# A change to a kernel

A Trainium2 kernel in raw Bass. Each change is traced through the code before it is run; then its result is given, and at the end why.

## The inputs

From the reference program:

~~~python
D_MODEL = 1024
BATCH = 1
SEQ = 512
DEPTH = 2
DEC_BATCH = 8
DEC_SEQ = 4
PAST_LEN = 4096
PAGE_SIZE = 128
N_EVEN = (DEPTH + 1) // 2
N_ODD = DEPTH // 2
N_VMIX = max(N_ODD - 1, 0)
MIX_A = D_MODEL // 2
H_A = 4
DV_A = MIX_A // H_A
DK_A = DV_A // 2
KA_DIM = H_A * DK_A
GK_RANK = 16
GK_NORM = 16.0
MIX_B = D_MODEL - MIX_A
H_B = 4
DV_B = MIX_B // H_B
N_B = 128
KB_DIM = H_B * N_B
SPLIT_SIZES = (KA_DIM, KA_DIM, MIX_A, MIX_A, GK_RANK, KB_DIM, KB_DIM, MIX_B, MIX_B)
IN_EVEN = sum(SPLIT_SIZES)
CHUNK = 64
LB_FLOOR = 1e-20
N_C = 64
H_C = D_MODEL // N_C
D_DECAY_LORA = 64
D_AAA_LORA = 64
D_MV_LORA = 32
D_GATE_LORA = 128
FFN_DIM = -(-8 * D_MODEL // (3 * 256)) * 256
PLE_DIM = 256
RMS_EPS = 1e-6
GN_EPS = 64e-5
kernel_name = 'gla_hgrn2_rwkv7_hybrid_step'
~~~

The reference program's inputs, by name, type and shape:

~~~text
x_prompt: float32 [1, 512, 1024]
x_sample: float32 [8, 4, 1024]
p_prompt: float32 [2, 1, 512, 256]
p_sample: float32 [2, 8, 4, 256]
state_gla: float32 [1, 8, 4, 64, 128]
state_hgrn: float32 [1, 8, 4, 128, 128]
state_rwkv: float32 [1, 8, 16, 64, 64]
state_shift: float32 [1, 8, 1024]
norm_mix: float32 [2, 1024]
norm_ffn: float32 [2, 1024]
norm_ple: float32 [2, 1024]
norm_final: float32 [1024]
w_in_even: float32 [1, 1024, 3600]
w_gk2: float32 [1, 16, 256]
b_gk: float32 [1, 256]
gla_norm: float32 [1, 128]
hgrn_gamma: float32 [1, 512]
hgrn_norm: float32 [1, 128]
w_out_even: float32 [1, 1024, 1024]
rw_mu: float32 [1, 6, 1024]
rw_wr: float32 [1, 1024, 1024]
rw_wk: float32 [1, 1024, 1024]
rw_wv: float32 [1, 1024, 1024]
rw_wo: float32 [1, 1024, 1024]
rw_w0: float32 [1, 1024]
rw_w1: float32 [1, 1024, 64]
rw_w2: float32 [1, 64, 1024]
rw_a0: float32 [1, 1024]
rw_a1: float32 [1, 1024, 64]
rw_a2: float32 [1, 64, 1024]
rw_v0: float32 [0, 1024]
rw_v1: float32 [0, 1024, 32]
rw_v2: float32 [0, 32, 1024]
rw_g1: float32 [1, 1024, 128]
rw_g2: float32 [1, 128, 1024]
rw_kk: float32 [1, 1024]
rw_ka: float32 [1, 1024]
rw_rk: float32 [1, 16, 64]
rw_lnw: float32 [1, 1024]
rw_lnb: float32 [1, 1024]
w_ffn_gate: float32 [2, 1024, 2816]
w_ffn_up: float32 [2, 1024, 2816]
w_ffn_down: float32 [2, 2816, 1024]
w_ple: float32 [2, 256, 1024]
w_ple_gate: float32 [2, 1024, 1024]
~~~

## The kernel

This version passes the check below. Parts that the changes do not touch are left out, as marked.

~~~python
from contextlib import ExitStack
import numpy as np
import concourse.bass as bass
from concourse import mybir
F32 = mybir.dt.float32
F32R = mybir.dt.float32r
ACT = mybir.ActivationFunctionType
ALU = mybir.AluOpType
ds = bass.ds
P = 128
D = 1024
KT = D // P
TP = 512
NB, ST = 8, 4
TS = NB * ST
T = TP + TS
TH = T // 2
# ... lines 18 to 21 left out
HA, DKA, HB, NBK, DV = 4, 64, 4, 128, 128
# ... lines 23 to 28 left out
HC, NC = 16, 64
CO = 32
NCO = T // CO
# ... lines 32 to 35 left out
    def done(self, step):
        self.n += 1
        assert (self.name, step) not in self.seen, (self.name, step)
        self.seen[self.name, step] = self.n
        return self.sem, 1
# ... lines 41 to 44 left out
    def at(self, step):
        if self.known is not None:
            return self.sem, self.known[self.name, step]
        return self.sem, 1
# ... lines 49 to 51 left out
VCOL = {}
# ... lines 53 to 55 left out
        VCOL[_name] = (_half, _at, _rows)
# ... lines 57 to 99 left out
def trunk(nc, a, o, known, seen, stop=99):
    ctx = ExitStack()
    with ctx:
# ... lines 103 to 112 left out
        hT = sb("hT", [P, KT, T])
        xs_byte = (nc.sbuf_base + 31) // 32 * 32
        xs = sb("x_split", [P, 2 * KT * T], F32R)
        xh = xs[:, 0:KT * T].rearrange("p (k t) -> p k t", k=KT)
        xl = xs[:, KT * T:2 * KT * T].rearrange("p (k t) -> p k t", k=KT)
# ... lines 118 to 120 left out
        ident = sb("ident", [P, P])
        ones = sb("ones", [P, P])
        vec = sb("vectors", [P, 2, P])
        eps = sb("epsilons", [P, 3])
        eps_rms, eps_gn, bias17 = eps[:, 0:1], eps[:, 1:2], eps[:, 2:3]
        tab = sb("tables", [P, TABC])
        MIXC = 30016
        mix_byte = (nc.sbuf_base + 31) // 32 * 32
        mix = sb("mix", [P, MIXC])
        ps = ctx.enter_context(nc.psum_tensor("ps", [P, 8, 512], F32))
        def col(name, i=0):
            half, at, _ = VCOL[name]
            return vec[:, half, at + i:at + i + 1]
# ... lines 134 to 136 left out
        mm_ok = [sem("productA"), sem("productB")]
        bank_free = [sem("banksA_read"), sem("banksB_read")]
# ... lines 139 to 178 left out
        used = {}
# ... lines 180 to 185 left out
        def each(eng, n, name, body, first=0):
# ... lines 187 to 194 left out
        def sp_stage(sp, name):
            n, units = stages[name]
            def load(i):
                for s, (w, c, step, row, kt, _) in enumerate(units):
# ... lines 199 to 201 left out
                    src = w[row:row + kt * P, :].rearrange("(k p) n -> p k n", p=P)
# ... lines 203 to 210 left out
        def act_head(act, name, s, i):
# ... lines 212 to 215 left out
        def dve_rest(dve, name, s, i):
# ... lines 217 to 220 left out
        def ahead(split, eng, name, s, i, last):
            if not last:
                split(eng, name, s, i + 1)
                return
            at = order.index(name) + 1
            while at < len(order) and len(stages[order[at]][1]) <= s:
                at += 1
            if at < len(order):
                split(eng, order[at], s, 0)
        def token_halves(name):
            return (slice(0, TP // 2), slice(TP // 2, T)) if name in ("rw_r", "rw_v") else (slice(0, TH), slice(TH, T))
        def unit_products(pe, name, i, s, ready=None, freed=False, between=None):
            _, _, _, _, kt, (uh, ul) = stages[name][1][s]
            use = used[name][s] + i
            pe.wait_ge(head_ok[s], use + 1)
            pe.wait_ge(rest_ok[s], use + 1)
            pe.wait_ge(bank_free[s], use)
            for k in range(kt):
                if ready is not None:
                    ready(pe, k)
                for w, x, first in ((wh, uh, True), (wh, ul, False), (wl, uh, False)):
                    for h, half in enumerate(token_halves(name)):
                        mm = pe.matmul(ps[:, 2 * s + h, 0:half.stop - half.start], w[:, s, k * P:(k + 1) * P],
                                       x[:, k, half], start=first and k == 0, stop=k == kt - 1 and w is wl)
                if freed and k < kt - 1:
                    mm.then_inc(x_free, 1)
                if between is not None and k == kt // 2:
                    between()
            mm.then_inc(mm_ok[s], 1)
        def pe_stage(pe, name, ready=None, freed=False):
# ... lines 251 to 254 left out
            first = 0
            if ready is not None:
                for s in range(len(units)):
                    unit_products(pe, name, 0, s, ready if s == 0 else None, freed and n == 1)
                first = 1
            each(pe, n, name, products, first)
        def out2(s):
            return ps[:, 2 * s:2 * s + 2, 0:TH]
        def two(ap):
            return ap.rearrange("p (h t) -> p h t", h=2)
        def cols(at, *shape):
            n = int(np.prod(shape))
            ap = mix[:, at:at + n]
            if len(shape) == 2:
                return ap.rearrange("p (a b) -> p a b", a=shape[0])
            if len(shape) == 3:
                return ap.rearrange("p (a b c) -> p a b c", a=shape[0], b=shape[1])
            return ap
        xtok = cols(0, 5, D)
        vrow = cols(5 * D, 2, P)
        gate = cols(8 * T, KT, T)
# ... lines 276 to 298 left out
        vx = alias[:, 2816:4864].rearrange("p (a b v) -> p a b v", a=2, b=NB)
# ... lines 300 to 364 left out
            dve.tensor_copy(vec[:, 1, 0:104], ps[:, 7, 0:104]).then_inc(*E0.dve.done("vec"))
# ... lines 366 to 374 left out
        def clear_sum(dve, n):
            dve.memset(n.sum, 0.0).then_inc(sum_ok, 1)
        def square(act, n, s, t):
            act.wait_ge(sum_ok, t + n.sums)
            act.activation(n.sq[:, s, :], hT[:, ds(t, 1), :].rearrange("p one t -> p (one t)"),
                           ACT.Square).then_inc(sq_ok, 1)
        def add_squares(dve, n, s, t):
            dve.wait_ge(sq_ok, t + (n.squares + 1))
            dve.wait_ge(sum_ok, t + (n.sums + 1))
            dve.tensor_tensor(n.sum, n.sum, n.sq[:, s, :], ALU.add).then_inc(sum_ok, 1)
# ... lines 385 to 470 left out
        def pe_even_in(pe):
            for u, (name, i, s, last) in enumerate(even_units):
                between = (lambda: value_rows(pe, u - 1)) if u - 1 in value_tile else None
# ... lines 474 to 685 left out
        def masked(dve, j):
            h = jobs[j][1]
            b0 = 4
# ... lines 689 to 735 left out
        def pe_scores(pe, j):
            kt, h = jobs[j]
            _, r0, dk = rows(h)
            b0 = 4
# ... lines 740 to 767 left out
        def key_rows_even(pe, j):
            b0 = 4 + 2 * (j % 2)
# ... lines 770 to 899 left out
        def act_chunks(act):
            for j in range(KTILES):
                b0 = 4 + 2 * (j % 2)
# ... lines 903 to 931 left out
            for kt in range(KTILES):
                if kt < 2:
                    dst = o["gla_prompt"][0, 0][2 * kt:2 * kt + 2].rearrange("h k v -> (h k) v")
                else:
                    dst = o["hgrn_prompt"][0, 0][kt - 2]
                act.dma_start(dst, state[NCE % 3][:, kt, :]).then_inc(prompt_out, 16)
            act.wait_ge(*E5.pe.at("ms"))
            act.activation(rstd_s, ps[:, 0, 8 * TS:16 * TS].rearrange("p (h t) -> p h t", h=8), ACT.Ln, bias=eps_rms,
                           scale=1.0 / DV).then_inc(*E5.act.done("ms"))
            for first in (0, 4):
                for h in range(first, first + 4):
                    act.wait_ge(*E5.pe.at(f"m{h}"))
                    act.activation(factor[:, h, :], ps[:, 3 + 4 * (h % 2), 0:TP], ACT.Ln, bias=eps_rms,
                                   scale=1.0 / DV).then_inc(*E5.act.done(f"m{h}"))
# ... lines 946 to 951 left out
        def dve_chunks(dve):
            for c in range(NCE):
                for kt in range(KTILES):
                    src = ps[:, kv_bank(c, kt), (kt % 4) * DV:(kt % 4 + 1) * DV]
# ... lines 956 to 1054 left out
        def add_stage(name, ready, norm=None):
            n, units = stages[name]
            def pe_part(pe):
                pe_stage(pe, name, ready)
            def act_part(act):
                def body(i, last):
                    for s in range(2):
                        act.wait_ge(mm_ok[s], used[name][s] + i + 1)
                        ahead(act_head, act, name, s, i, last)
                        if norm is not None:
                            act.wait_ge(bank_free[s], used[name][s] + i + 1)
                            square(act, norm, s, 2 * i + s)
                each(act, n, name, body)
            def dve_part(dve):
                if norm is not None:
                    clear_sum(dve, norm)
                def body(i, last):
                    for s in range(2):
                        dve.wait_ge(mm_ok[s], used[name][s] + i + 1)
                        h = hT[:, ds(2 * i + s, 1), :].rearrange("p one (h t) -> p (one h) t", h=2)
                        dve.tensor_tensor(h, h, out2(s), ALU.add).then_inc(bank_free[s], 1)
                        ahead(dve_rest, dve, name, s, i, last)
                        if norm is not None:
                            add_squares(dve, norm, s, 2 * i + s)
                each(dve, n, name, body)
            return pe_part, act_part, dve_part
# ... lines 1081 to 1095 left out
        norm_f1 = Norm("ffn1", lambda k: col("norm_ffn", 8 + k), "up10", 3, at=21760)
# ... lines 1097 to 1102 left out
        def tail_of(i):
# ... lines 1104 to 1116 left out
            def pe_in(pe):
                pe.wait_ge(*S.dma.at("p"))
                for tt in range(5):
                    n = P if tt < 4 else TS
                    bank = 4 + tt if tt < 2 else 6 + tt % 2
# ... lines 1122 to 1127 left out
            def dve_in(dve):
                for tt in range(5):
                    n = P if tt < 4 else TS
                    bank = 4 + tt if tt < 2 else 6 + tt % 2
# ... lines 1132 to 1261 left out
        O2 = Section("odd_quads")
        O3 = Section("odd_gate")
        kb = mix[:, 0:8704].rearrange("p (i n b s t) -> p i b n s t", i=KT // 2, n=NCO, b=2, s=2)
        keys_of = lambda t: kb[:, t // 2, t % 2]
        qrF = mix[:, 8704:17408].rearrange("p (i s t) -> p i s t", i=KT, s=2)
# ... lines 1267 to 1269 left out
        v_sample = mix[:, 21504:21760].rearrange("p (i t) -> p i t", i=KT)
        v_of = lambda t: v_prompt[:, t // 2, t % 2]
        xn = cols(21760, KT, T)
        hs = mix[:, 0:8704].rearrange("p (i n b v) -> p i b n v", i=KT // 2, n=NCO, b=2)[:, :, :, 0:NB, :]
# ... lines 1274 to 1276 left out
        gs = cols(SC0 + 6 * T, T)
        omka = mix[:, SC0 + 7 * T:SC0 + 7 * T + KT]
        shT = mix[:, SC0 + 7 * T + 8:SC0 + 7 * T + 88]
        hst = mix[:, SC0:SC0 + 512].rearrange("p (i v) -> p i v", i=KT)
        rb_ = mix[:, SC0 + 512:SC0 + 1536].rearrange("p (g i v) -> p g i v", g=2, i=KT)
        lio = mix[:, SC0 + 1536:SC0 + 1536 + 1024]
# ... lines 1283 to 1294 left out
        s16 = tab[0:HC, 0:T]
        same = tab[:, 544:672]
# ... lines 1297 to 1299 left out
        batO = tab[:, 1088:1096]
# ... lines 1301 to 1311 left out
        def act_mix2(act):
# ... lines 1313 to 1318 left out
            for i in range(KT):
                act.wait_ge(*O0.pe.at(f"w2{i}"))
                b0 = 2 * (i % 2)
# ... lines 1322 to 1368 left out
        def pe_mix(pe):
# ... lines 1370 to 1384 left out
            for i in range(KT):
                b0 = 2 * (i % 2)
# ... lines 1387 to 1538 left out
        def dve_k(dve):
            for i, s, t, last in units_of("rw_k"):
                if t == KT - 1:
                    dve_x(dve, "rw_g1")
                dve.wait_ge(mm_ok[s], used["rw_k"][s] + i + 1)
# ... lines 1544 to 1549 left out
                dve.tensor_scalar(chunked(t2), keys_of(t)[:, :, 0, :], col("rw_ka", t), omka[:, t:t + 1], ALU.mult,
                                  ALU.add).then_inc(*O1.dve.done(f"f{t}"))
                dve.wait_ge(*O1.dve.at(f"f{t}"))
                dve.wait_ge(*O1.act.at(f"k{t}"))
                dve.tensor_tensor(two(t2), two(t2), out2(s), ALU.mult).then_inc(*O1.dve.done(f"kp{t}"))
                dve.wait_ge(*O1.dve.at(f"kp{t}"))
                dve.sem_inc(bank_free[s], 1)
# ... lines 1557 to 1575 left out
            dve.tensor_scalar(two(n16), ps[0:HC, 4:6, 0:TH], 1e-24, None, ALU.max).then_inc(*O1.dve.done("n16"))
            dve.tensor_copy(two(s16), ps[0:HC, 6:8, 0:TH]).then_inc(*O1.dve.done("s16"))
        def act_g1(act):
            for i, s, t, last in units_of("rw_g1"):
                act.wait_ge(mm_ok[s], used["rw_g1"][s] + i + 1)
                ahead(act_head, act, "rw_g1", s, i, last)
                act.activation(two(gs), out2(s), ACT.Sigmoid).then_inc(bank_free[s], 1)
        def dve_v(dve):
            for i, s, t, last in units_of("rw_v"):
                dve.wait_ge(mm_ok[s], used["rw_v"][s] + i + 1)
# ... lines 1586 to 1590 left out
                dve.tensor_copy(v_sample[:, t, :], ps[:, 2 * s + 1, TP // 2:T - TP // 2]).then_inc(bank_free[s], 1)
# ... lines 1592 to 1615 left out
        QUADS = TP // P
        slot_in = [sem("state_in_even"), sem("state_in_odd")]
        slot_out = [sem("state_out_even"), sem("state_out_odd")]
        id32 = mix[:, SC0 + 3072:SC0 + 3072 + CO]
        g2, spread = mix[:, 21760:21760 + D], mix[0:HC, 21760 + D:21760 + 2 * D]
# ... lines 1621 to 1631 left out
        vus = [quad[:, 0:2048].rearrange("p (j i g v) -> p j i g v", j=4, i=4, g=2),
# ... lines 1633 to 1638 left out
        kb_sample = mix[:, 24320:24832].rearrange("p (i b c) -> p i b c", i=KT // 2, b=2)
# ... lines 1640 to 1665 left out
        def pe_prepare(pe, q):
            if q == 0:
                for s in range(2):
                    pe.wait_ge(bank_free[s], used["rw_o"][s])
# ... lines 1670 to 1728 left out
        def act_prepare(act, q):
            last = (len(chunks_of(q)) - 1) // 2
            for kind, x, by, bank in parts_of(q):
# ... lines 1732 to 1735 left out
                elif by == "act":
                    act.wait_ge(*O2.pe.at(name))
                    if kind == "vt":
                        act.activation(vus[q % 2][:, x, :, :, :], ps[:, bank, :].rearrange("p (i g v) -> p i g v", i=4, g=2),
                                       ACT.Copy).then_inc(*O2.act.done(name))
                    elif kind == "kt":
                        dst = kb_pairs[:, :, 4 * q + x, :] if q < QUADS else kb_sample.rearrange("p i b c -> p i (b c)")
                        act.activation(dst, ps[:, bank, :].rearrange("p (i c) -> p i c", i=KT // 2), ACT.Copy).then_inc(
                            *O2.act.done(name))
                    elif kind == "P":
                        w = 128 * len(chunks_of(q))
                        act.activation(pp[:, 0:w], ps[:, bank, 0:w], ACT.Copy).then_inc(*O2.act.done(name))
                    else:
                        act.activation(hs[:, :, :, x, :], ps[:, bank, :].rearrange("p (i b v) -> p i b v", i=4, b=2),
                                       ACT.Copy).then_inc(*O2.act.done(name))
                yield
        def scores_to(eng, q, p):
            nb = 4 * len(chunks_of(q))
            for g in range(2):
                r = 64 * p + 32 * g
                dst = aT[r:r + 32, 0:32 * nb].rearrange("p (n t) -> p n t", t=CO)
                src = scs[q % 2][64 * p + 32:64 * p + 64, g, 0:nb, 0:CO]
# ... lines 1758 to 1762 left out
        def dve_prepare(dve, q):
# ... lines 1764 to 1774 left out
            for kind, x, by, bank in parts_of(q):
                if by == "dve":
                    name = part_name(q, kind, x)
                    dve.wait_ge(*O2.pe.at(name))
                    if kind == "sc":
# ... lines 1780 to 1785 left out
                        if x == last:
# ... lines 1787 to 1793 left out
                            dve.tensor_tensor(blocks(xTq, q), id32.unsqueeze(1).to_broadcast([P, nb, CO]),
                                              blocks(bT, q), ALU.subtract).then_inc(*O2.dve.done(f"X{q}1"))
                            next_level(dve, q, 2)
                    elif kind == "vt":
                        dve.tensor_copy(vus[q % 2][:, x, :, :, :],
                                        ps[:, bank, :].rearrange("p (i g v) -> p i g v", i=4, g=2)).then_inc(
                            *O2.dve.done(name))
                    elif kind == "X":
                        dve.tensor_tensor(xTq[:, 0:32 * nb], xTq[:, 0:32 * nb], ps[:, bank, 0:32 * nb],
                                          ALU.subtract).then_inc(*O2.dve.done(name))
                        if x < level_count(q):
                            next_level(dve, q, x + 1)
                    elif kind == "st":
                        dve.tensor_copy(hs[:, :, :, x, :], ps[:, bank, :].rearrange("p (i b v) -> p i b v", i=4, b=2)).then_inc(
# ... lines 1808 to 1814 left out
        def next_level(dve, q, level):
# ... lines 1816 to 1818 left out
            dve.tensor_tensor(blocks(bT, q), blocks(aT, q),
                              lvO[:, level - 1, :].unsqueeze(1).to_broadcast([P, w // CO, CO]), ALU.mult).then_inc(
# ... lines 1821 to 1824 left out
        def pe_chunk(pe, q, j, preparation):
# ... lines 1826 to 1865 left out
            mm.then_inc(*O2.pe.done(f"U{n}"))
            go_on(preparation, 1)
            pe.wait_ge(*O2.act.at(f"U{n}"))
            pe.wait_ge(*O2.dve.at(f"U{n}"))
# ... lines 1870 to 1876 left out
            if not sample:
                for i, p, g in places:
                    r, c = slice(64 * p, 64 * p + 64), g ^ p
                    mm = pe.matmul(ps[64 * c:64 * c + 64, 5 + p, i * NC:(i + 1) * NC], key_rows(q, j, i, c)[r],
# ... lines 1881 to 1883 left out
        def act_chunks_odd(act, q, preparation):
            vu = vus[q % 2]
            for j in chunks_of(q):
                n = 4 * q + j
                act.wait_ge(*O2.pe.at(f"R{n}"))
                act.activation(rb_, ps[:, 2, 0:256].rearrange("p (i v) -> p i v", i=4), ACT.Copy).then_inc(
                    *O2.act.done(f"R{n}"))
                go_on(preparation, 2)
                act.wait_ge(*O2.pe.at(f"U{n}"))
                act.activation(vu[32:64, j, :, :, :].rearrange("p i g v -> p g i v"),
                               ps[32:64, 3:5, 0:256].rearrange("p g (i v) -> p g i v", i=4), ACT.Copy,
                               scale=-1.0).then_inc(*O2.act.done(f"U{n}"))
                go_on(preparation, 1)
                act.wait_ge(*O2.pe.at(f"o{n}"))
                if q < QUADS:
                    act.wait_ge(*O2.dve.at(f"h{n}"))
                act.activation(qrF[:, :, 0, CO * n:CO * n + CO].rearrange("p (i b) t -> p b i t", b=2), out_sum,
                               ACT.Copy).then_inc(*O2.act.done(f"o{n}"))
                go_on(preparation, 2)
        def dve_chunks_odd(dve, q, preparation):
            vu = vus[q % 2]
            for j in chunks_of(q):
                n = 4 * q + j
                go_on(preparation, 2)
                dve.wait_ge(*O2.pe.at(f"U{n}"))
                dve.tensor_scalar(vu[96:128, j, :, :, :].rearrange("p i g v -> p g i v"),
                                  ps[96:128, 3:5, 0:256].rearrange("p g (i v) -> p g i v", i=4), -1.0, None,
                                  ALU.mult).then_inc(*O2.dve.done(f"U{n}"))
                go_on(preparation, 1)
                if q == QUADS:
                    continue
                dve.wait_ge(*O2.pe.at(f"o{n}"))
                if n > 0:
                    dve.tensor_tensor(hst_b, hst_b, state_sum, ALU.add).then_inc(*O2.dve.done(f"h{n}"))
                else:
                    dve.tensor_copy(hst_b, state_sum).then_inc(*O2.dve.done(f"h{n}"))
                dve.wait_ge(*O2.dve.at(f"h{n}"))
                by4 = hst.rearrange("p (s i) v -> p s i v", s=2)
                dve.tensor_tensor(by4, by4, wc[:, :, :, n:n + 1].to_broadcast([P, 2, 4, NC]), ALU.mult).then_inc(
                    *O2.dve.done(f"H{n}"))
                go_on(preparation, 2)
        def pool_states(pool):
            pool.wait_ge(*O1.pe.at("sps"))
            pool.wait_ge(*O1.dve.at("s16"))
            for b in range(NB):
                if b >= 2:
                    pool.wait_ge(*O2.pe.at(f"st{b - 2}"))
# ... lines 1931 to 1980 stand in the diff
            dve.tensor_tensor(h, h, ps[:, new_bank(i), :].rearrange("p (b v) -> p b v", b=NB), ALU.add).then_inc(
                *O2.dve.done(f"na{i}"))
# ... lines 1983 to 2136 stand in the diff
        odd_late = [dict(gpsimd=pool_states)]
        def all_quads(eng, prepare, chunks):
            go_on(prepare(eng, 0), len(parts_of(0)))
            for q in range(QUADS + 1):
                preparation = prepare(eng, q + 1) if q < QUADS else iter(())
                chunks(eng, q, preparation)
                go_on(preparation, len(parts_of(QUADS - 1)))
        def pe_chunks_odd(pe, q, preparation):
            for j in chunks_of(q):
                pe_chunk(pe, q, j, preparation)
        odd_late += [dict(tensor=lambda e: all_quads(e, pe_prepare, pe_chunks_odd),
# ... lines 2148 to 2157 stand in the diff
        todo = [
            dict(sync=lambda e: [sp_stage(e, n) for n in order[:order.index("rw_r")]]),
            dict(vector=first_counts),
            dict(tensor=pe_embed, scalar=act_embed, vector=dve_embed),
            dict(scalar=lambda e: [act_head(e, "f_b", s, 0) for s in range(2)],
                 vector=lambda e: [dve_rest(e, "f_b", s, 0) for s in range(2)]),
            norm_part(norm0),
            dict(tensor=pe_even_in, scalar=act_even_in, vector=dve_even_in, gpsimd=pool_scores),
            dict(tensor=pe_chunks, scalar=act_chunks, vector=dve_chunks, gpsimd=pool_chunks),
            dict(scalar=act_gate, vector=dve_gate),
            dict(tensor=out_even[0], scalar=out_even[1], vector=out_even[2]),
            dict(scalar=act_hgrn_out),
        ] + tail_parts[0] + [
            dict(sync=lambda e: [sp_stage(e, n) for n in order[order.index("rw_r"):order.index("rw_o") + 1]]),
        ] + odd_parts + odd_late + [
            dict(sync=lambda e: [sp_stage(e, n) for n in order[order.index("rw_o") + 1:]]),
        ] + tail_parts[1] + [
            norm_part(norm_y), dict(tensor=pe_final, scalar=act_final, gpsimd=pool_final),
        ]
        todo = todo[:stop]
        with nc.Block() as block:
            @block.sync
            def _(sp):
                for part in todo:
                    if "sync" in part:
                        part["sync"](sp)
            @block.tensor
            def _(pe):
                for part in todo:
                    if "tensor" in part:
                        part["tensor"](pe)
            @block.scalar
            def _(act):
                for part in todo:
                    if "scalar" in part:
                        part["scalar"](act)
            @block.vector
            def _(dve):
                for part in todo:
# ... lines 2197 to 2203 left out
_INS = ["x_prompt", "x_sample", "p_prompt", "p_sample", "state_gla", "state_hgrn", "state_rwkv", "state_shift",
        "norm_mix", "norm_ffn", "norm_ple", "norm_final", "w_in_even", "w_gk2", "b_gk", "gla_norm", "hgrn_gamma",
        "hgrn_norm", "w_out_even", "rw_mu", "rw_wr", "rw_wk", "rw_wv", "rw_wo", "rw_w0", "rw_w1", "rw_w2", "rw_a0",
        "rw_a1", "rw_a2", "rw_g1", "rw_g2", "rw_kk", "rw_ka", "rw_rk", "rw_lnw", "rw_lnb", "w_ffn_gate", "w_ffn_up",
        "w_ffn_down", "w_ple", "w_ple_gate"]
_OUTS = [("y_prompt", (1, TP, D)), ("y_sample", (NB, ST, D)), ("gla_prompt", (1, 1, HA, DKA, DV)),
# ... lines 2210 to 2233 left out
~~~

## The check

Each version is built for the chip and then run in the instruction-level simulator with its race detector on. The run must end, and the outputs must be finite and agree with the reference within bounds. A version can fail by a data race, a semaphore race, a deadlock, NaN or inf, wrong values, a read of memory that it has not written, or a refusal by the build. The simulator fills memory that was never written with NaN and refuses most reads of bytes that still belong to an earlier tile.

## Change 1, to the kernel above

~~~diff
--- before.py
+++ after.py
@@ -1931,50 +1931,37 @@
                 pool.dma_start(lio[64 * (b % 2):64 * (b % 2) + 64, :].rearrange("p (h k) -> p h k", h=HC),
                                a["state_rwkv"][0, b].rearrange("h v k -> v h k")).then_inc(slot_in[b % 2], 16)
         vux2 = [quad[:, 2048 + 512 * k:2560 + 512 * k] for k in range(4)]
-        new_bank = lambda i: (i % 2) + 6 * (i // 2 % 2)
-        def pe_new_states(pe):
-            pe.wait_ge(*O2.act.at(f"o{4 * QUADS}"))
-            for i in range(4):
-                if i >= 2:
-                    pe.wait_ge(*O2.dve.at(f"ns{2 * i - 3}"))
-                for g in range(2):
-                    pe.wait_ge(*O2.dve.at(f"vx{2 * i + g}"))
-                    for p in range(2):
-                        r, c = slice(64 * p, 64 * p + 64), g ^ p
-                        mm = pe.matmul(ps[64 * c:64 * c + 64, new_bank(2 * i + p), :], kb_sample[r, i, c, :],
-                                       vux2[(2 * i + g) % 4][r, :], start=True, stop=True)
-                mm.then_inc(*O2.pe.done(f"ns{i}"))
-            for b in range(NB + 1):
-                b0 = 2 + 2 * (b % 2)
-                if b == 0:
-                    pe.wait_ge(*O2.dve.at(f"ns{KT - 1}"))
-                elif b >= 2:
-                    pe.wait_ge(*O2.act.at(f"so{b - 2}"))
-                    pe.wait_ge(*O2.dve.at(f"so{b - 2}"))
-                for i in range(KT):
-                    src = hs[:, i // 2, i % 2, b, :] if b < NB else hst[:, i, :]
-                    mm = pe.transpose(ps[0:64, b0 + i // 4, (i % 4) * P:(i % 4 + 1) * P], src, ident[:, :])
-                mm.then_inc(*O2.pe.done(f"so{b}"))
-        def dve_new_states(dve):
-            dve.wait_ge(*O2.act.at(f"U{4 * QUADS}"))
-            dve.wait_ge(*O2.dve.at(f"U{4 * QUADS}"))
-            for i in range(4):
-                for g in range(2):
-                    k = 2 * i + g
-                    if k >= 4:
-                        dve.wait_ge(*O2.pe.at(f"ns{i - 2}"))
-                    dve.tensor_tensor(vux2[k % 4].rearrange("p (b v) -> p b v", b=NB),
-                                      vus[0][:, 0, i, g, :].unsqueeze(1).to_broadcast([P, NB, NC]),
-                                      batO.unsqueeze(2).to_broadcast([P, NB, NC]), ALU.mult).then_inc(
-                        *O2.dve.done(f"vx{k}"))
-                if i > 0:
-                    new_state(dve, 2 * i - 2)
-                    new_state(dve, 2 * i - 1)
-            new_state(dve, KT - 2)
-            new_state(dve, KT - 1)
-            dve.wait_ge(*O2.dve.at(f"ns{KT - 1}"))
-            for b in range(NB + 1):
-                state_rows(dve, O2.dve, b)
+        new_bank = lambda i: 6 + i % 2
+        late_tiles = [KT, *range(KT)]
+        def pe_new_states(pe, i):
+            if i > 0:
+                pe.wait_ge(*O2.dve.at(f"ns{2 * i - 1}"))
+            for g in range(2):
+                pe.wait_ge(*O2.pool.at(f"vx{2 * i + g}"))
+                for p in range(2):
+                    r, c = slice(64 * p, 64 * p + 64), g ^ p
+                    mm = pe.matmul(ps[64 * c:64 * c + 64, new_bank(p), :], kb_sample[r, i, c, :],
+                                   vux2[(2 * i + g) % 4][r, :], start=True, stop=True)
+            mm.then_inc(*O2.pe.done(f"ns{i}"))
+        def pe_state_rows(pe, b):
+            if b == 0:
+                pe.wait_ge(*O2.dve.at(f"ns{KT - 1}"))
+            else:
+                pe.wait_ge(*O2.act.at(f"so{b - 1}"))
+            for i in range(KT):
+                src = hs[:, i // 2, i % 2, b, :] if b < NB else hst[:, i, :]
+                mm = pe.transpose(ps[0:64, 6 + i // 4, (i % 4) * P:(i % 4 + 1) * P], src, ident[:, :])
+            mm.then_inc(*O2.pe.done(f"so{b}"))
+        def pool_masked_values(pool):
+            pool.wait_ge(*O2.act.at(f"U{4 * QUADS}"))
+            pool.wait_ge(*O2.dve.at(f"U{4 * QUADS}"))
+            for k in range(KT):
+                if k >= 4:
+                    pool.wait_ge(*O2.pe.at(f"ns{k // 2 - 2}"))
+                pool.tensor_tensor(vux2[k % 4].rearrange("p (b v) -> p b v", b=NB),
+                                   vus[0][:, 0, k // 2, k % 2, :].unsqueeze(1).to_broadcast([P, NB, NC]),
+                                   batO.unsqueeze(2).to_broadcast([P, NB, NC]), ALU.mult).then_inc(
+                    *O2.pool.done(f"vx{k}"))
         def new_state(dve, i):
             dve.wait_ge(*O2.pe.at(f"ns{i // 2}"))
             h = hs[:, i // 2, i % 2, :, :]
@@ -1983,154 +1970,206 @@
             dve.wait_ge(*O2.dve.at(f"na{i}"))
             dve.tensor_tensor(h, h, wc[:, i // 4, i % 4, 16:24].unsqueeze(2).to_broadcast([P, NB, NC]), ALU.mult).then_inc(
                 *O2.dve.done(f"ns{i}"))
-        def state_rows(eng, signal, b):
-            half = 0 if signal is O2.act else 1
-            eng.wait_ge(*O2.pe.at(f"so{b}"))
+        def act_state_rows(act, b):
+            act.wait_ge(*O2.pe.at(f"so{b}"))
             if b >= 2:
-                eng.wait_ge(slot_out[b % 2], 16 * (b // 2))
-            elif half == 0:
-                eng.wait_ge(*O2.pe.at(f"st{NB - 2 + b}"))
-            dst = lio[64 * (b % 2):64 * (b % 2) + 64, half * 512:half * 512 + 512]
-            src = ps[0:64, 2 + 2 * (b % 2) + half, :]
-            if half == 0:
-                eng.activation(dst, src, ACT.Copy).then_inc(*signal.done(f"so{b}"))
+                act.wait_ge(slot_out[b % 2], 16 * (b // 2))
             else:
-                eng.tensor_copy(dst, src).then_inc(*signal.done(f"so{b}"))
+                act.wait_ge(*O2.pe.at(f"st{NB - 2 + b}"))
+            act.activation(lio[64 * (b % 2):64 * (b % 2) + 64, :].rearrange("p (h k) -> p h k", h=2), ps[0:64, 6:8, :],
+                           ACT.Copy).then_inc(*O2.act.done(f"so{b}"))
         def pool_out(pool):
             pool.wait_ge(*O2.pe.at(f"o{4 * QUADS - 1}"))
             pool.dma_start(g2, a["rw_g2"][0]).then_inc(*O3.dma.loaded("g2"))
             pool.dma_start(spread, a["head_spread"]).then_inc(*O3.dma.loaded("all"))
+            pool_masked_values(pool)
             for b in range(NB + 1):
                 pool.wait_ge(*O2.act.at(f"so{b}"))
-                pool.wait_ge(*O2.dve.at(f"so{b}"))
                 dst = o["rwkv_sample"][0, b] if b < NB else o["rwkv_prompt"][0, 0]
                 pool.dma_start(dst.rearrange("h v k -> v h k"),
                                lio[64 * (b % 2):64 * (b % 2) + 64, :].rearrange("p (h k) -> p h k", h=HC)).then_inc(
                     slot_out[b % 2], 16)
-        ot, xc, sqo, rso, bo = (cols(2 * D + 2 * T * i, 2, T) for i in range(5))
-        gate_w = nc.alloc_sbuf_tensor_at("gate_w_split", [P, 2, D], F32R, offset=mix_byte)
-        spread_r = nc.alloc_sbuf_tensor_at("head_spread_r", [P, D], F32R, offset=mix_byte + 4 * 7488)
-        gate_x = nc.alloc_sbuf_tensor_at("gate_x_split", [P, 4, T], F32R, offset=mix_byte + 4 * 23808)
-        gsh, gsl, s16h, s16l = gate_x[:, 0, :], gate_x[:, 1, :], gate_x[0:HC, 2, :], gate_x[0:HC, 3, :]
-        def act_ogate(act):
-            act.wait_ge(*O2.pe.at(f"so{NB}"))
-            act.wait_ge(*O2.act.at(f"o{4 * QUADS}"))
-            def outputs(i):
-                if i >= 2:
-                    act.wait_ge(*O3.dve.at(f"xc{i - 2}"))
-                act.activation(ot[:, i % 2, :], qrF[:, i, 0, :], ACT.Copy).then_inc(*O3.act.done(f"o{i}"))
-            outputs(0)
+        gate_w = [nc.alloc_sbuf_tensor_at(name, [P, D], F32R, offset=mix_byte + 4 * at)
+                  for name, at in (("gate_w_head", 1024), ("gate_w_rest", 3200))]
+        spread_r = nc.alloc_sbuf_tensor_at("head_spread_r", [P, D], F32R, offset=mix_byte + 4 * 5376)
+        gate_x = nc.alloc_sbuf_tensor_at("gate_x_split", [P, 2, T], F32R, offset=mix_byte + 4 * 7552)
+        sum_x = nc.alloc_sbuf_tensor_at("head_sum_split", [P, 2, T], F32R, offset=mix_byte + 4 * 24832)
+        gsh, gsl, s16h, s16l = gate_x[:, 0, :], gate_x[:, 1, :], sum_x[0:HC, 0, :], sum_x[0:HC, 1, :]
+        lnw, lnb = (vec[:, VCOL[n][0], VCOL[n][1]:VCOL[n][1] + KT] for n in ("rw_lnw", "rw_lnb"))
+        def values_of(i):
+            return qrF[:, :, 0, TP:T] if i == KT else qrF[:, i, 0, 0:TP]
+        def factors_of(i):
+            return qrF[:, :, 1, TP:T] if i == KT else qrF[:, i, 1, 0:TP]
+        def late_bank(first, i):
+            bank = ps[:, first + late_tiles.index(i) % 2, :]
+            return bank[:, 0:KT * TS].rearrange("p (k t) -> p k t", k=KT) if i == KT else bank
+        def pe_late(pe):
+            pe.wait_ge(*O2.act.at(f"o{4 * QUADS}"))
+            for q in range(KT + 2):
+                if q <= KT:
+                    if q >= 2:
+                        pe.wait_ge(*O3.dve.at(f"xc{late_tiles[q - 2]}"))
+                    pe.matmul(late_bank(0, late_tiles[q]), same, values_of(late_tiles[q]), start=True, stop=True).then_inc(
+                        *O3.pe.done(f"mean{late_tiles[q]}"))
+                if q >= 1:
+                    pe_variance(pe, q - 1)
+                    pe_bonus(pe, q - 1)
+                if q == 2:
+                    pe_gate_factor(pe, KT)
+                if q in (2, 4, 6, 8):
+                    pe_new_states(pe, (q - 2) // 2)
+            for i in range(2):
+                pe_gate_factor(pe, i)
+        def pe_variance(pe, q):
+            i = late_tiles[q]
+            pe.wait_ge(*O3.act.at(f"sq{i}"))
+            if q >= 2:
+                pe.wait_ge(*O3.act.at(f"ln{late_tiles[q - 2]}"))
+            pe.matmul(late_bank(2, i), same, factors_of(i), start=True, stop=True).then_inc(*O3.pe.done(f"var{i}"))
+        def pe_bonus(pe, q):
+            i = late_tiles[q]
+            if q == 0:
+                pe.wait_ge(*O3.act.at("heads"))
+                pe.wait_ge(*O3.dve.at("rests"))
+                for k in range(KT):
+                    for x, first in ((s16h, True), (s16l, False)):
+                        mm = pe.matmul(ps[:, 4, k * TS:(k + 1) * TS], spread_r[0:HC, k * P:(k + 1) * P], x[:, TP:T],
+                                       start=first, stop=not first)
+            else:
+                pe.wait_ge(*O3.dve.at(f"bo{late_tiles[q - 1]}"))
+                for x, first in ((s16h, True), (s16l, False)):
+                    mm = pe.matmul(ps[:, 4, :], spread_r[0:HC, i * P:(i + 1) * P], x[:, 0:TP], start=first, stop=not first)
+            mm.then_inc(*O3.pe.done(f"bonus{i}"))
+        def pe_gate_factor(pe, i):
+            if i < KT:
+                pe.wait_ge(*O3.dve.at((f"bo{KT - 1}", f"y{KT}", *(f"y{k}" for k in range(KT)))[i]))
+            for k in range(KT) if i == KT else (i,):
+                out = ps[:, 5, k * TS:(k + 1) * TS] if i == KT else ps[:, 4 + i % 2, :]
+                t = slice(TP, T) if i == KT else slice(0, TP)
+                tile = slice(k * P, (k + 1) * P)
+                pe.matmul(out, gate_w[0][:, tile], gsh[:, t], start=True, stop=False)
+                pe.matmul(out, gate_w[0][:, tile], gsl[:, t], start=False, stop=False)
+                mm = pe.matmul(out, gate_w[1][:, tile], gsh[:, t], start=False, stop=True)
+            mm.then_inc(*O3.pe.done(f"g{i}"))
+        def act_late(act):
             act.wait_ge(*O3.dma.at("all"))
             act.wait_ge(*O1.dve.at("s16"))
             act.activation(s16h, s16, ACT.Copy)
             act.activation(spread_r[0:HC, :], spread, ACT.Copy)
             act.activation(gsh, gs, ACT.Copy)
-            act.activation(gate_w[:, 0, :], g2, ACT.Copy).then_inc(*O3.act.done("heads"))
-            for i in range(-1, KT):
-                if i + 1 < KT:
-                    act.wait_ge(*O3.dve.at(f"xc{i + 1}"))
-                    act.activation(sqo[:, (i + 1) % 2, :], xc[:, (i + 1) % 2, :], ACT.Square).then_inc(
-                        *O3.act.done(f"sq{i + 1}"))
-                    if i + 2 < KT:
-                        outputs(i + 2)
-                    rs = rso[:, (i + 1) % 2, :]
-                    act.wait_ge(*O3.pe.at(f"var{i + 1}"))
-                    act.activation(two(rs), ps[:, 6:8, 0:TH], ACT.Ln, bias=eps_gn, scale=1.0 / NC).then_inc(
-                        *O3.act.done(f"ln{i + 1}"))
-                    act.wait_ge(*O3.act.at(f"ln{i + 1}"))
-                    act.activation(rs, rs, ACT.Exp, scale=-0.5).then_inc(*O3.act.done(f"rs{i + 1}"))
-                if i >= 0:
-                    gated_head(act, i)
-        def gated_head(act, k):
-            act.wait_ge(*O3.dve.at(f"y{k}"))
-            act.activation(xh[:, k, :], bo[:, k % 2, :], ACT.Copy).then_inc(*O3.act.done(f"h{k}"))
-        def pe_ogate(pe):
-            pe.wait_ge(*O2.act.at(f"so{NB}"))
-            pe.wait_ge(*O2.dve.at(f"so{NB}"))
-            def mean(i):
-                pe.wait_ge(*O3.act.at(f"o{i}"))
-                if i > 0:
-                    pe.wait_ge(*O3.dve.at(f"xc{i - 1}"))
-                for h in range(2):
-                    mm = pe.matmul(ps[:, 4 + h, 0:TH], same, ot[:, i % 2, h * TH:(h + 1) * TH], start=True, stop=True)
-                mm.then_inc(*O3.pe.done(f"mean{i}"))
-            def variance(i):
-                pe.wait_ge(*O3.act.at(f"sq{i}"))
-                if i > 0:
-                    pe.wait_ge(*O3.act.at(f"ln{i - 1}"))
-                for h in range(2):
-                    mm = pe.matmul(ps[:, 6 + h, 0:TH], same, sqo[:, i % 2, h * TH:(h + 1) * TH], start=True, stop=True)
-                mm.then_inc(*O3.pe.done(f"var{i}"))
-            mean(0)
-            variance(0)
+            act.activation(gate_w[0][:, :], g2, ACT.Copy).then_inc(*O3.act.done("heads"))
+            for i in late_tiles[0:5]:
+                act_square(act, i)
+            for i in late_tiles[0:5]:
+                act_log(act, i)
+            for i in late_tiles[5:7]:
+                act_square(act, i)
+            act.wait_ge(*O3.act.at(f"ln{late_tiles[4]}"))
+            act.activation(factors_of(KT), factors_of(KT), ACT.Exp, scale=-0.5)
+            act.activation(qrF[:, 0:4, 1, 0:TP], qrF[:, 0:4, 1, 0:TP], ACT.Exp, scale=-0.5).then_inc(*O3.act.done("rs0"))
+            for i in late_tiles[7:]:
+                act_square(act, i)
+            for i in late_tiles[5:]:
+                act_log(act, i)
+            act.wait_ge(*O3.act.at(f"ln{KT - 1}"))
+            act.activation(qrF[:, 4:8, 1, 0:TP], qrF[:, 4:8, 1, 0:TP], ACT.Exp, scale=-0.5).then_inc(*O3.act.done("rs4"))
+            act.wait_ge(*O2.pe.at("ns3"))
             for i in range(KT):
-                if i == 0:
-                    pe.wait_ge(*O3.act.at("heads"))
-                    pe.wait_ge(*O3.dve.at("rests"))
-                else:
-                    pe.wait_ge(*O3.dve.at(f"y{i - 1}"))
-                tile = slice(i * P, (i + 1) * P)
-                for h in range(2):
-                    half = slice(h * TP // 2, T if h else TP // 2)
-                    n = half.stop - half.start
-                    pe.matmul(ps[:, h, 0:n], spread_r[0:HC, tile], s16h[:, half], start=True, stop=False)
-                    pe.matmul(ps[:, h, 0:n], spread_r[0:HC, tile], s16l[:, half], start=False, stop=True)
-                for h in range(2):
-                    half = slice(h * TH, (h + 1) * TH)
-                    pe.matmul(ps[:, 2 + h, 0:TH], gate_w[:, 0, tile], gsh[:, half], start=True, stop=False)
-                    pe.matmul(ps[:, 2 + h, 0:TH], gate_w[:, 0, tile], gsl[:, half], start=False, stop=False)
-                    mm = pe.matmul(ps[:, 2 + h, 0:TH], gate_w[:, 1, tile], gsh[:, half], start=False, stop=True)
-                mm.then_inc(*O3.pe.done(f"g{i}"))
-                if i + 1 < KT:
-                    mean(i + 1)
-                    variance(i + 1)
-        def dve_ogate(dve):
-            dve.wait_ge(*O3.act.at("heads"))
-            dve.tensor_tensor(s16l, s16, s16h.bitcast(F32), ALU.subtract)
-            dve.tensor_tensor(gsl, gs, gsh.bitcast(F32), ALU.subtract)
-            dve.tensor_tensor(gate_w[:, 1, :], g2, gate_w[:, 0, :].bitcast(F32), ALU.subtract).then_inc(
-                *O3.dve.done("rests"))
-            def centred(i):
-                dve.wait_ge(*O3.pe.at(f"mean{i}"))
-                if i >= 2:
-                    dve.wait_ge(*O3.dve.at(f"on{i - 2}"))
-                    dve.wait_ge(*O3.act.at(f"sq{i - 2}"))
-                dve.scalar_tensor_tensor(out=two(xc[:, i % 2, :]), in0=ps[:, 4:6, 0:TH], scalar=-1.0 / NC,
-                                         in1=two(ot[:, i % 2, :]), op0=ALU.mult, op1=ALU.add).then_inc(
-                    *O3.dve.done(f"xc{i}"))
-            centred(0)
+                act.wait_ge(*O3.dve.at(f"y{i}"))
+                act.activation(xh[:, i, :], qrF[:, i, 0, :], ACT.Copy).then_inc(*O3.act.done(f"h{i}"))
+                if i in (2, 4, 6):
+                    act_state_rows(act, i // 2 - 1)
+        def act_square(act, i):
+            act.wait_ge(*O3.dve.at(f"xc{i}"))
+            act.activation(factors_of(i), values_of(i), ACT.Square).then_inc(*O3.act.done(f"sq{i}"))
+        def act_log(act, i):
+            act.wait_ge(*O3.pe.at(f"var{i}"))
+            act.activation(factors_of(i), late_bank(2, i), ACT.Ln, bias=eps_gn, scale=1.0 / NC).then_inc(
+                *O3.act.done(f"ln{i}"))
+        def dve_late(dve):
+            for q in range(KT + 2):
+                if q <= KT:
+                    i = late_tiles[q]
+                    x = values_of(i)
+                    dve.wait_ge(*O3.pe.at(f"mean{i}"))
+                    dve.scalar_tensor_tensor(out=x, in0=late_bank(0, i), scalar=-1.0 / NC, in1=x, op0=ALU.mult,
+                                             op1=ALU.add).then_inc(*O3.dve.done(f"xc{i}"))
+                if q == 1:
+                    dve.wait_ge(*O3.act.at("heads"))
+                    dve.tensor_tensor(s16l, s16, s16h.bitcast(F32), ALU.subtract)
+                    dve.tensor_tensor(gsl, gs, gsh.bitcast(F32), ALU.subtract)
+                    dve.tensor_tensor(gate_w[1][:, :], g2, gate_w[0].bitcast(F32)[:, :], ALU.subtract).then_inc(
+                        *O3.dve.done("rests"))
+                if q >= 1:
+                    dve_bonus(dve, late_tiles[q - 1])
+                if q in (2, 4, 6, 8):
+                    new_state(dve, q - 2)
+                    new_state(dve, q - 1)
+            dve_late_samples(dve)
             for i in range(KT):
-                y, x = bo[:, i % 2, :], xc[:, i % 2, :]
-                dve.wait_ge(*O3.pe.at(f"g{i}"))
-                if i >= 2:
-                    dve.wait_ge(*O3.dve.at(f"l{i - 2}"))
-                dve.tensor_tensor(y[:, 0:TP].rearrange("p (h k t) -> p h k t", h=2, k=4),
-                                  ps[:, 0:2, 0:TP // 2].rearrange("p h (k t) -> p h k t", k=4),
-                                  v_of(i).rearrange("p (h k) t -> p h k t", h=2), ALU.mult)
-                dve.tensor_tensor(y[:, TP:T], ps[:, 1, TP // 2:T - TP // 2], v_sample[:, i, :], ALU.mult).then_inc(
-                    *O3.dve.done(f"bo{i}"))
-                if i + 1 < KT:
-                    centred(i + 1)
-                if i > 0:
-                    gated_rest(dve, i - 1)
-                dve.wait_ge(*O3.act.at(f"rs{i}"))
-                dve.scalar_tensor_tensor(out=x, in0=x, scalar=col("rw_lnw", i), in1=rso[:, i % 2, :], op0=ALU.mult,
+                x = values_of(i)
+                by_pairs = x.rearrange("p (k t) -> p k t", k=KT)
+                dve.wait_ge(*O3.act.at(f"rs{i // 4 * 4}"))
+                dve.scalar_tensor_tensor(out=x, in0=x, scalar=col("rw_lnw", i), in1=factors_of(i), op0=ALU.mult,
                                          op1=ALU.mult).then_inc(*O3.dve.done(f"n{i}"))
                 dve.wait_ge(*O3.dve.at(f"n{i}"))
-                dve.scalar_tensor_tensor(out=y, in0=x, scalar=col("rw_lnb", i), in1=y, op0=ALU.add,
+                dve.scalar_tensor_tensor(out=by_pairs, in0=by_pairs, scalar=col("rw_lnb", i), in1=v_of(i), op0=ALU.add,
                                          op1=ALU.add).then_inc(*O3.dve.done(f"on{i}"))
                 dve.wait_ge(*O3.dve.at(f"on{i}"))
-                dve.tensor_tensor(two(y), two(y), ps[:, 2:4, 0:TH], ALU.mult).then_inc(*O3.dve.done(f"y{i}"))
-            gated_rest(dve, KT - 1)
-        def gated_rest(dve, k):
+                dve.wait_ge(*O3.pe.at(f"g{i}"))
+                dve.tensor_tensor(x, x, ps[:, 4 + i % 2, :], ALU.mult).then_inc(*O3.dve.done(f"y{i}"))
+                if i > 0:
+                    late_rest(dve, i - 1)
+            late_rest(dve, KT - 1)
+        def dve_bonus(dve, i):
+            dve.wait_ge(*O3.pe.at(f"bonus{i}"))
+            if i == KT:
+                mm = dve.tensor_tensor(v_sample, v_sample, ps[:, 4, 0:KT * TS].rearrange("p (k t) -> p k t", k=KT), ALU.mult)
+            else:
+                mm = dve.tensor_tensor(v_of(i), v_of(i), ps[:, 4, :].rearrange("p (k t) -> p k t", k=KT), ALU.mult)
+            mm.then_inc(*O3.dve.done(f"bo{i}"))
+        def dve_late_samples(dve):
+            x, gate = values_of(KT), ps[:, 5, 0:KT * TS].rearrange("p (k t) -> p k t", k=KT)
+            dve.wait_ge(*O3.act.at("rs0"))
+            dve.wait_ge(*O3.pe.at(f"g{KT}"))
+            for n, (other, op) in enumerate(((factors_of(KT), ALU.mult), (lnw.unsqueeze(2).to_broadcast([P, KT, TS]), ALU.mult),
+                                             (lnb.unsqueeze(2).to_broadcast([P, KT, TS]), ALU.add), (v_sample, ALU.add),
+                                             (gate, ALU.mult))):
+                name = f"y{KT}" if n == 4 else f"late{n}"
+                dve.tensor_tensor(x, x, other, op).then_inc(*O3.dve.done(name))
+                dve.wait_ge(*O3.dve.at(name))
+        def late_rest(dve, k):
             dve.wait_ge(*O3.act.at(f"h{k}"))
-            dve.tensor_tensor(xl[:, k, :], bo[:, k % 2, :], xh[:, k, :].bitcast(F32), ALU.subtract).then_inc(
+            dve.tensor_tensor(xl[:, k, :], qrF[:, k, 0, :], xh[:, k, :].bitcast(F32), ALU.subtract).then_inc(
                 *O3.dve.done(f"l{k}"))
         def o_ready(pe, k):
-            if k == 0:
-                pe.wait_ge(*O3.dve.at(f"y{KT - 1}"))
+            if 2 <= k + 2 < KT:
+                pe_gate_factor(pe, k + 2)
+            if k in (2, 4, 6):
+                pe_state_rows(pe, k // 2 - 1)
             pe.wait_ge(*O3.dve.at(f"l{k}"))
-        out_odd = add_stage("rw_o", o_ready, norm_f1)
+        def pe_rw_o(pe):
+            for u in range(KT):
+                between = (lambda: pe_state_rows(pe, u + 2)) if 1 <= u < KT - 1 else None
+                unit_products(pe, "rw_o", u // 2, u % 2, o_ready if u == 0 else None, between=between)
+        def act_rw_o(act):
+            for u in range(KT):
+                i, s = u // 2, u % 2
+                if 1 <= u < KT - 1:
+                    act_state_rows(act, u + 2)
+                act.wait_ge(mm_ok[s], used["rw_o"][s] + i + 1)
+                ahead(act_head, act, "rw_o", s, i, u >= KT - 2)
+                act.wait_ge(bank_free[s], used["rw_o"][s] + i + 1)
+                square(act, norm_f1, s, u)
+        def dve_rw_o(dve):
+            clear_sum(dve, norm_f1)
+            for u in range(KT):
+                i, s = u // 2, u % 2
+                dve.wait_ge(mm_ok[s], used["rw_o"][s] + i + 1)
+                h = two(hT[:, u, :])
+                dve.tensor_tensor(h, h, out2(s), ALU.add).then_inc(bank_free[s], 1)
+                ahead(dve_rest, dve, "rw_o", s, i, u >= KT - 2)
+                add_squares(dve, norm_f1, s, u)
         def states_out(eng):
             eng.wait_ge(slot_out[0], 16 * (NB // 2 + 1))
             eng.wait_ge(slot_out[1], 16 * (NB // 2))
@@ -2148,10 +2187,8 @@
                           scalar=lambda e: all_quads(e, act_prepare, act_chunks_odd),
                           vector=lambda e: all_quads(e, dve_prepare, dve_chunks_odd))]
         odd_late += [
-            dict(tensor=pe_new_states, scalar=lambda e: [state_rows(e, O2.act, b) for b in range(NB + 1)],
-                 vector=dve_new_states, gpsimd=pool_out),
-            dict(tensor=pe_ogate, scalar=act_ogate, vector=dve_ogate),
-            dict(tensor=out_odd[0], scalar=lambda e: (out_odd[1](e), states_out(e)), vector=out_odd[2]),
+            dict(tensor=pe_late, scalar=act_late, vector=dve_late, gpsimd=pool_out),
+            dict(tensor=pe_rw_o, scalar=lambda e: (act_rw_o(e), states_out(e)), vector=dve_rw_o),
         ]
         OUTS = 2 + 5
         tail_parts = [tail_of(0), tail_of(1)]
~~~

### Trace

1. Hunks in order.
- Hunk 1: `new_bank` becomes banks 6/7. `late_tiles = [8, 0, 1, ..., 7]` is added. `pe_new_states` is split per i, and `pe_state_rows` transposes into banks 6:8. The `vux2` products move from DVE to Pool and signal `O2.pool` `vx{k}`.
- Hunk 2a: `act_state_rows` copies both banks 6:8 to `lio`, and the DVE half is removed. `pool_out` calls `pool_masked_values`.
- Hunk 2b: new placements in `mix`: `gate_w` at 1024 and 3200, `spread_r` at 5376, `gate_x` at 7552, `sum_x` at 24832.
- Hunk 2c: `pe_late`, `act_late` and `dve_late` work in place in `qrF`. Mean uses banks 0/1, variance 2/3, bonus 4, gate 4/5. Signals include `mean, xc, sq, var, ln, rs, bonus, bo, g, y, h, l`.
- Hunk 2d: the `rw_o` stage is written out by hand, with gate factors and state rows interleaved.
- Hunk 3: `odd_late` lists the new parts.

2. Do the new placements overlap live data? `hs` has i=4, n=17, b=2, v=64, so each i spans 2176 columns, of which n<8 takes 1024. `hs` therefore occupies 0..1024, 2176..3200, 4352..5376 and 6528..7552. The new tensors occupy 1024..2048, 3200..4224, 5376..6400 and 7552..8640, all in the gaps. Those gaps held `kb`, which PE read during the quads. ACT writes `gate_w[0]`, `spread_r` and `gsh` after its `act.wait_ge(*O2.pe.at(f"o{n}"))` with n=16, DVE writes `gate_w[1]` and `gsl` after its wait on ACT `heads`, and the Trainium skill, "TensorE: Matmul & The Clock Gate", states that matmuls finish in program order, so those PE reads are complete. `sum_x` spans 24832..25920 and starts where `kb_sample` (24320:24832) ends. Its earlier tenants are in lines left out.

3. Pool operands. `vux2`, `vus[0]` and `batO` are SBUF views, so no PSUM operand reaches GpSimd. The reads of `vus[0][:, 0]` follow the waits on ACT and DVE `U16`. Slot reuse: k=4,5 wait `ns0` and k=6,7 wait `ns1`, the PE groups that read slots 0,1 and 2,3. Whether `Section` has a `pool` member is in lines left out.

4. PE program in `pe_late`, run by hand.
- q=0: `mean8` into bank 0, after ACT `o16`.
- q=1: `mean0` into bank 1. `pe_variance(0)` waits `sq8` and gives `var8` in bank 2. `pe_bonus(0)` waits `heads` and `rests` and writes bank 4.
- q=2: waits `xc8`, then `mean1` into bank 0. `pe_variance(1)` waits `sq0` and gives `var0` in bank 3. `pe_bonus(1)` waits `bo8`. Then the gate for tile 8 into bank 5, and `ns0` into banks 6/7.
- q=3: waits `xc0`, then `mean2` into bank 1. `pe_variance(pe, 2)` has i = `late_tiles[2]` = 1, waits `sq1`, and then runs `pe.wait_ge(*O3.act.at(f"ln{late_tiles[q - 2]}"))`, which is `ln8`.
- q=4: `mean3`, issued only after the q=3 waits are met.

5. ACT program in `act_late`. After `heads`, `for i in late_tiles[0:5]: act_square(act, i)` runs tiles 8, 0, 1, 2, 3. Only afterwards does `for i in late_tiles[0:5]: act_log(act, i)` begin, whose first signal is `ln8`. Each square starts with `act.wait_ge(*O3.dve.at(f"xc{i}"))`, so ACT cannot reach `ln8` until `xc3` has been signalled.

6. DVE program in `dve_late`. `xc{i}` for i = `late_tiles[q]` follows `dve.wait_ge(*O3.pe.at(f"mean{i}"))`. Tile 3 is `late_tiles[4]`, so `xc3` needs PE `mean3`. Before that, DVE at q=3 gives `xc2` and then enters `dve_bonus` for `late_tiles[2]` = 1, waiting on `bonus1`. PE issues `bonus1` at q=3 directly after `pe_variance(pe, 2)`.

7. Can `ln8` arrive while PE stands at q=3? PE waits for ACT `ln8`. ACT waits, at the fifth square, for DVE `xc3`. DVE waits for `bonus1` and later for `mean3`, both of which lie behind the PE wait in PE's own stream. The ACT counter at that point has reached `sq2`. `done` numbers the steps in issue order, so `ln8` is two counts further on (`sq3`, then `ln8`), and no other engine increments that semaphore. Each `wait_ge` holds its engine's stream, and this raw Bass program has no scheduler to reorder it. With only two variance banks, PE can run two variances ahead of the first log, while ACT demands five squares first. The cycle PE → ACT → DVE → PE is closed on every schedule.

8. Is a race met before the stall? PSUM accesses up to q=3:
- Bank 0: `mean1` waits `xc8`, the DVE reader of `mean8`. Bank 1: `mean2` waits `xc0`.
- Banks 2/3: each is written once, and neither is read before the stall. Earlier readers were ACT `R16` and the two `U16` copies. `pe_chunk` waits on both `U{n}` signals, and `o16` follows `R16` on ACT.
- Bank 4: `bonus0` waits `bo8`. The eight sample groups each close before the next `start`. The Trainium skill, "PSUM — Partial Sum Buffer", says that such a start clears bits and not data, so the finished columns stay readable.
- Bank 5: the tile-8 gate has no wait of its own, but `pe_late` opens on ACT `o16`, and ACT `o15` waited on DVE `h15`, the last `state_sum` read.
- Banks 6/7: `ns0` has only the `vx` waits and the opening `o16` wait. Which preparation parts last read these banks is set in lines left out.

In SBUF, `xc` rewrites `qrF[:, :, 0]` after the mean that read it, and `s16l`, `gsl` and `gate_w[1]` follow the wait on `heads`. The printed lines order all of these accesses.

9. The places past the stall, briefly. The Exp steps wait on `ln3` and `ln7`, so the same-engine reads are guarded. `xh` writes wait `ns3` and `y{i}`. Gate factor i≥2 waits `y{i-2}`, the reader of bank 4 + i%2, while i=0 waits `bo7` and i=1 waits `y8`. State rows b=0..2 come from `o_ready` at k=2,4,6 and b=3..8 from u=1..6, which covers all nine. Each waits on ACT `so{b-1}` before reusing banks 6:8, and `pool_out` dropped its wait on the removed DVE `so`. Final `slot_out` counts are 5·16 and 4·16, matching `states_out`. The `between` lambda is called inside the same iteration, so `u` is current.

10. Weighing. The cycle of step 7 rests on printed lines alone and holds on every schedule, a few instructions into the late part. The other candidates, earlier tenants of `sum_x`, earlier readers of banks 6/7 and the `pool` member, depend on omitted lines, and no printed line shows a fault there. The forecast is a deadlock: PE held on `ln8`, ACT on `xc3`, DVE on `bonus1`.

Verdict before the run: it deadlocks (chance of passing: 2 in 100).

### Result

The version deadlocked.

~~~text
DeadlockException: Deadlock detected!
simulate(): machine quiescent with 43 timeline(s) still parked — deadlock:
  core 0 I-11353: parked on SemWait { wait: SyncWait { sync_type: semaphore, id: 205, ant_name: Some("odd_gate_act"), wait_mode: sem_ge_imm, wait_value: Some(7), wait_reg: None }, receive_overhead_ns: 29 }
  core 0 I-15393: parked on SemWait { wait: SyncWait { sync_type: semaphore, id: 206, ant_name: Some("odd_gate_dve"), wait_mode: sem_ge_imm, wait_value: Some(9), wait_reg: None }, receive_overhead_ns: 8 }
[cut]
~~~

## Trying a fix

Step 7 found this cycle. `odd_gate_act` 7 is `ln8` (`heads`, five squares, then the log), PE's wait; `odd_gate_dve` 9 is `xc3`, ACT's. The message is cut before `bonus1`. Each log must precede the square that outruns two variance banks; `act_late` sets that order.

~~~diff
--- before.py
+++ after.py
@@ -2061,5 +2061,4 @@
             for i in late_tiles[0:5]:
                 act_square(act, i)
-            for i in late_tiles[0:5]:
                 act_log(act, i)
             for i in late_tiles[5:7]:
~~~

Each log now needs only its own square's variance, so `ln8` precedes `sq0` and both banks recycle. The later group, tiles 4 to 7, makes four squares before `ln4`; `mean7` precedes the variance of tile 6 that waits `ln4`, so that order closes. Counts are renumbered, and Exp still follows its five logs. The risk is a fault behind the stall: state rows, reused columns or left-out tenants. The printed waits there hold, so passing is likely. Chance of passing: 82 in 100.

The patched version passed the check.

The run confirms that the reordering ends the deadlock; the patched version was not run on a chip. It cures the fault with more order than needed: four squares could precede `ln8`. Given up are the first five tiles' batched squares and two variances in flight. The square that must come after `ln8` is the fifth, `sq3`: PE issues `mean2`, which the fourth needs through `xc2`, before it waits on `ln8`, and `mean3` only behind that wait. Tiles 4 to 7 needed no mending.

## Why change 1 failed

The rule that decides comes from the code: each engine's stream stops at a `wait_ge`, and streams that wait on each other in a circle never move. Before the change, `act_ogate` took the Ln of each tile before the next tile's Square, so no batch could outrun the variance banks.

A chip would hang too (not run): the Trainium skill, "Debugging Trainium Hangs", lists unsatisfiable semaphore waits as a cause of hangs.

The trace in hindsight. Step 7 decided it, on the hand runs of steps 4 to 6. Three statements were false, none bearing on the verdict. Step 9 says that each state row waits on ACT `so{b-1}`, but b=0 waits on DVE `ns7`. Step 2 puts the earlier tenants of `sum_x` in lines left out, but one is printed: `xn = cols(21760, KT, T)` spans 21760..26112, and only its uses are left out. Step 8 says that `ns0` has only the `vx` waits and the opening `o16` wait, but PE's stream has by then also waited on `sq8`, `heads`, `rests`, `xc8`, `sq0` and `bo8`. A run that reached the late part settles step 3's doubt: `O2.pool` exists and the build accepted it. Steps 2 and 8 rested on left-out lines for the earlier uses of the columns of `sum_x` and the last readers of banks 6/7. The patched version keeps those placements and waits and passed, so the simulator finds no fault there. Step 9 traced code past the stall; the patched version ran it and passed.

To carry over. When a change batches one engine's steps over several tiles, find the first wait in the partner engine's stream for a signal that comes after the batch, and check that no step of the batch needs, directly or through a third engine, work that the partner issues behind that wait.
